# A change to a kernel

A Trainium2 kernel in Tile. Each change is traced through the code before it is run; then its result is given, and at the end why.

## The inputs

From the reference program:

~~~python
D_MODEL = 2048
BATCH = 1
SEQ = 512
DEPTH = 2
GRID_W = 64
CTX_LEN = 256
HEAD_DIM = 128
HALF_DIM = HEAD_DIM // 2
AXIS_FREQS = HEAD_DIM // 4
ROPE_THETA = 10000.0
N_HEADS_A = 8
N_KV_A = 2
N_HEADS_B = 8
N_KV_B = 2
G_A = N_HEADS_A // N_KV_A
G_B = N_HEADS_B // N_KV_B
Q_BLOCK = 128
WINDOW = 128
BAND = Q_BLOCK + 2 * WINDOW
ATTN_SCALE = HEAD_DIM ** -0.5
NEG_INF = -1e30
Q_W = (N_HEADS_A + N_HEADS_B) * HEAD_DIM
KV_A_W = N_KV_A * HEAD_DIM
KV_B_W = N_KV_B * HEAD_DIM
KV_W = 2 * KV_A_W + 2 * KV_B_W
ATTN_WIDTH = Q_W
EVEN_IN = Q_W + KV_W + ATTN_WIDTH
POOL_WIDTH = D_MODEL
POOL_SIZES = (2, 4, 8, 16)
N_POOL_GROUPS = len(POOL_SIZES)
POOL_GROUP = POOL_WIDTH // N_POOL_GROUPS
ODD_IN = 2 * POOL_WIDTH
EPS = 1e-6
N_EVEN = (DEPTH + 1) // 2
N_ODD = DEPTH // 2
DEPTH_2 = 1
SB_HEADS = D_MODEL // (2 * HEAD_DIM)
RET_HEADS = D_MODEL // (2 * HEAD_DIM)
SB_WIDTH = SB_HEADS * HEAD_DIM
RET_WIDTH = RET_HEADS * HEAD_DIM
MIX_WIDTH = SB_WIDTH + RET_WIDTH
RET_CHUNK = 128
def setup_inputs(seed=0):
    out = dict(first_inputs(seed))
    for name, value in second_inputs(seed + 1).items():
        if name != "x":
            out[name + "_2"] = value
    return out
def setup_inputs(seed=0):
    import zlib
    import numpy as np
    out = dict(_drawn_inputs(seed))
    spreads = {}
    factors = {'ev_pre_g': 2.772,
     'ev_post_g': 3.002,
     'ev_q_norm': 8.0,
     'ev_k_norm': 8.0,
     'ev_sink': 8.0,
     'od_post_g': 3.659,
     'norm_gain_2': 4.48,
     'sb_q_gain_2': 8.0,
     'sb_k_gain_2': 8.0,
     'ret_norm_gain_2': 8.0}
    for name, (base, spread) in spreads.items():
        noise = np.random.default_rng([zlib.crc32(name.encode()), seed]).standard_normal(out[name].shape)
        drawn = base * np.exp(spread * noise) if base else spread * noise
        out[name] = __import__('jax').numpy.asarray(drawn.astype(out[name].dtype))
    for name, factor in factors.items():
        out[name] = (out[name] * factor).astype(out[name].dtype)
    return out
~~~

## The kernel

This version passes the check below. Parts that the changes do not touch are left out, as marked.

~~~python
import heapq
from contextlib import ExitStack
import numpy as np
import concourse.bass as bass
import concourse.tile as tile
from concourse import mybir
from concourse._compat import with_exitstack
F32 = mybir.dt.float32
F32R = mybir.dt.float32r
AF = mybir.ActivationFunctionType
ALU = mybir.AluOpType
AX = mybir.AxisListType
PSUM = bass.MemoryType.PSUM
DRAM = bass.MemoryType.DRAM
D = 2048
T = 512
CT = 256
HD = 128
KT = D // 128
# ... lines 20 to 29 left out
    off = 0
# ... lines 31 to 35 left out
def make_consts():
# ... lines 37 to 53 left out
    for g, w in enumerate(POOLS):
        for c, t in enumerate(list(range(8)) + list(range(T - 8, T))):
            lo, hi = max(t - w // 2, 0), min(t + w // 2, T)
# ... lines 57 to 71 left out
class Ticker:
    def __init__(self):
        self.now = 0
# ... lines 75 to 77 left out
        self.rate = 0.0
        self.credit = 0.0
    def at(self, dt, fn):
        self.n += 1
        heapq.heappush(self.q, (self.now + dt, self.n, fn))
    def tick(self):
        self.now += 1
        while self.q and self.q[0][0] <= self.now:
            heapq.heappop(self.q)[2]()
        if self.bg is not None:
            self.credit += self.rate
            while self.credit >= 1:
                self.credit -= 1
                if next(self.bg, None) is None:
                    break
# ... lines 93 to 98 left out
def kernel_body(ctx: ExitStack, tc: tile.TileContext, a):
    nc = tc.nc
    act, dve, pool_e, pe, sp = nc.scalar, nc.vector, nc.gpsimd, nc.tensor, nc.sync
    ctx.enter_context(tc.manual_schedule())
    nc.scalar.preload_act_table_set("natural_log_exp_and_others")
    gp = ctx.enter_context(tc.tile_pool(name="gp", bufs=1))
    wp = ctx.enter_context(tc.tile_pool(name="wp", bufs=3))
    lp = ctx.enter_context(tc.tile_pool(name="lp", bufs=3))
    pp = ctx.enter_context(tc.tile_pool(name="pp", bufs=1, space=PSUM))
    dp = ctx.enter_context(tc.tile_pool(name="dp", bufs=1, space=DRAM))
    g0 = pp.tile([128, 512], F32, name="g0")
    g1 = pp.tile([128, 512], F32, name="g1")
    bs = pp.tile([128, 1024], F32, name="bs")
    bt = pp.tile([128, 1024], F32, name="bt")
    bo = pp.tile([128, 512], F32, name="bo")
    bm = pp.tile([128, 512], F32, name="bm")
    S0, S1, T0, T1 = bs[:, 0:512], bs[:, 512:1024], bt[:, 0:512], bt[:, 512:1024]
    GB = [g0, g1]
    xd = dp.tile([KT, 128, T], F32, name="xd")
    yd = dp.tile([KT, 128, T], F32, name="yd")
    hhi = gp.tile([128, KT, T], F32R, name="hhi")
    hlo = [None] * KT
    vt = gp.tile([128, 384], F32, name="vt")
    cst = gp.tile([128, 706], F32, name="cst")
    ones = gp.tile([128, 128], F32, name="ones")
# ... lines 124 to 126 left out
    modv = gp.tile([128, 7, KT], F32, name="modv")
# ... lines 128 to 133 left out
    ident = cv("ident")
    tk = Ticker()
    def copy_a(out, in_):
        act.activation(out, in_, AF.Copy)
    def sub(out, x, y):
        dve.tensor_tensor(out=out, in0=x, in1=y, op=ALU.subtract)
    def add(out, x, y):
        dve.tensor_tensor(out=out, in0=x, in1=y, op=ALU.add)
    def mul(out, x, y):
        dve.tensor_tensor(out=out, in0=x, in1=y, op=ALU.mult)
    def split(src, hi, lo):
        copy_a(hi, src)
        sub(lo, src, hi)
    def mm3(out, ahi, alo, bhi, blo, start, stop):
        pe.matmul(out, lhsT=ahi, rhs=bhi, start=start, stop=False)
        pe.matmul(out, lhsT=ahi, rhs=blo, start=False, stop=False)
        pe.matmul(out, lhsT=alo, rhs=bhi, start=False, stop=stop)
    def rsqrt_mean(out, in_, n):
        act.activation(out, in_, AF.Ln, bias=eps_c, scale=1.0 / n)
        act.activation(out, out, AF.Exp, scale=-0.5)
    def silu_to(out, src, t1, t2):
        act.activation(t1, src, AF.Abs)
        act.activation(t1, t1, AF.Exp, scale=-1.0)
        act.activation(t1, t1, AF.Ln, bias=one_c)
        dve.scalar_tensor_tensor(out=t2, in0=src, scalar=0.0, in1=t1, op0=ALU.min, op1=ALU.subtract)
        act.activation(t2, t2, AF.Exp)
# ... lines 160 to 166 stand in the diff
            pcs, off = [], 0
# ... lines 168 to 216 stand in the diff
    kvw = ev_w[:, D:D + 1024]
    L1 = []
    def l1(kind, i):
        c0 = {"q": 0, "z": D + 1024, "kA": D, "vA": D + 256, "kB": D + 512, "vB": D + 768}[kind] + 128 * i
        L1.append((kind, i, c0))
# ... lines 222 to 239 left out
        return (h // 8) * 4096 + "qkvz".index(n) * 1024 + (h % 8) * 128
    spec_outer(1, [(kvw, 0, 1024)])
    for _, _, c0 in L1:
# ... lines 243 to 249 stand in the diff
    spec_wout(ev_o)
    spec_outer(1, [(od_w, 0, 512), (od_w, D, 384)])
    for j in L2:
# ... lines 253 to 255 left out
        else:
            c0 = 128 * j[1] + (D if j[0] == "z" else 0)
# ... lines 258 to 265 left out
    def kinner(bank, done):
        for c in range(2):
            hi, lo = feed.take()
# ... lines 269 to 277 left out
    def kouter(nk, width, items, pre):
        for c in range(KT // nk):
            hi, lo = feed.take()
            for kk in range(nk):
                k = c * nk + kk
                pre(k)
                for bank, off in items:
                    s = slice(kk * width + off, kk * width + off + 128)
                    mm3(bank, hi[:, s], lo[:, s], hhi[:, k, :], hlo[k], k == 0, k == KT - 1)
                tk.tick()
    st = ExitStack()
    sg = st.enter_context(tc.tile_pool(name="sg", bufs=1))
# ... lines 290 to 292 left out
    def vload(i, r, src, n, dst=None):
        sp.dma_start(out=vrow[r:r + n, i, :] if dst is None else vrow[r:r + n, i, dst[0]:dst[1]], in_=src)
    r16 = lambda v: v.rearrange("(r c) -> r c", c=128)
    vload(0, 0, r16(a["c"][0]), 16)
    vload(0, 16, r16(a["c_ctx"]), 16)
    vload(0, 32, r16(a["c_2"][0]), 16)
# ... lines 299 to 309 stand in the diff
    vload(1, 0, r16(a["od_mod_b"][0]), 48)
    vload(1, 48, r16(a["b_ada_2"][0]), 48)
# ... lines 312 to 334 left out
    def vcol(i, r, n=1):
        return vt[:, 128 * i + r:128 * i + r + n]
    csil = sg.tile([128, KT, 32], F32, name="csil")
    s1 = sg.tile([128, 48], F32, name="s1")
    s2 = sg.tile([128, 48], F32, name="s2")
    silu_to(sil, vt[:, 0:48], s1, s2)
    dve.memset(csil, 0.0)
    dve.tensor_copy(csil[:, :, 0], sil[:, 0:16])
    dve.tensor_copy(csil[:, :, 1], sil[:, 16:32])
    chi = sg.tile([128, KT, CT], F32R, name="chi")
# ... lines 345 to 384 stand in the diff
        for hf in range(2):
            s = ss.tile([128, 8, 256], F32, tag="slab", name="slab")
            for v in range(2):
                c0 = v * D + 128 * kb
                sp.dma_start(
                    out=s[:, :, 128 * v:128 * v + 128],
                    in_=modw[hf * 1024:(hf + 1) * 1024, c0:c0 + 128].rearrange("(k p) c -> p k c", p=128),
# ... lines 392 to 397 stand in the diff
    def start_gemv(kb):
        hs = slabs.pop(kb)
        for kt in range(16):
            j = kt % 4
# ... lines 402 to 410 left out
    def start_h(kb):
        ev = st2.pop(kb)
        for v in range(2):
            pe.matmul(bm[:, 256 + 2 * v:258 + 2 * v], lhsT=ev[:, 128 * v:128 * v + 128], rhs=cv("sel"), start=True, stop=True)
        ab = sg.tile([128, 4], F32, tag="ab", name="ab", bufs=2)
        dve.tensor_scalar(out=ab[:, 0:2], in0=bm[:, 256:258], scalar1=vcol(0, 48 + kb), scalar2=None, op0=ALU.add)
        dve.tensor_scalar(out=ab[:, 2:4], in0=bm[:, 258:260], scalar1=vcol(0, 64 + kb), scalar2=1.0, op0=ALU.add, op1=ALU.add)
# ... lines 418 to 424 stand in the diff
        hi, lo = feed.take()
        for bank, off in ((g0, 0), (g1, 128), (bo, 256)):
            mm3(bank, hi[:, off:off + 128], lo[:, off:off + 128], hhi[:, k, :], hlo[k], k == 0, k == 15)
# ... lines 428 to 440 stand in the diff
    MODS = {
        "ev_gate": (modw, 2 * D, 0, vcol(0, 48 + 32, 16)),
        "od_shift": (od_mw, 0, 0, vcol(1, 0, 16)),
        "od_scale": (od_mw, D, 0, vcol(1, 16, 16)),
        "od_gate": (od_mw, 2 * D, 0, vcol(1, 32, 16)),
# ... lines 446 to 449 left out
    done_mods = set()
    def mod_stream():
        jobs = [(n, ch, kt) for n in MODI for ch in range(4) for kt in range(16)]
        tiles = {}
# ... lines 454 to 532 stand in the diff
        if norm:
            s = pool.tile([128, T], F32, tag="t3", name="t3")
            act.activation(s, bank, AF.Square)
        mul(t1, bank, cos)
        mul(t2[0:64, :], bank[64:128, :], sin[0:64, :])
        mul(t2[64:128, :], bank[0:64, :], sin[64:128, :])
        if not norm:
            add(t1, t1, t2)
            finish(t1)
            return
        pool_e.tensor_tensor(out=t1, in0=t1, in1=t2, op=ALU.add)
        def later():
            pe.matmul(bm, lhsT=ones, rhs=s, start=True, stop=True)
# ... lines 546 to 552 stand in the diff
    cosg = ap.tile([128, T], F32, name="cosg")
    sing = ap.tile([128, T], F32, name="sing")
    def load_const(t, n):
        o, w = CONSTS[n]
        sp.dma_start(out=t, in_=a["consts"][:, o:o + w])
    def gain_tables(r, rs):
        load_const(cosg, "cos1")
        load_const(sing, "sin1")
        if r is not None:
# ... lines 562 to 569 stand in the diff
            ap.tile([128, T + CT], F32R, tag="khi", name="khi", bufs=2),
            ap.tile([128, T + CT], F32R, tag="klo", name="klo", bufs=2),
# ... lines 572 to 576 left out
    def k_done(h):
        def fin(t):
            if h < 2:
                split(t, kvt[h][0][:, 0:T], kvt[h][1][:, 0:T])
# ... lines 581 to 588 stand in the diff
                pe.transpose(bm[:, 128 * j:128 * j + 128], t[:, 128 * j:128 * j + 128], ident)
            b3 = bm[:, :].rearrange("p (s d) -> p s d", d=128)
            if h < 2:
# ... lines 592 to 604 stand in the diff
        for h in range(2):
            act.activation(jk[:, 0:128], ba[:, 128 * h:128 * h + 128], AF.Square, accum_out=ssk[:, 2 * t + h:2 * t + h + 1])
    rsqrt_mean(ssk, ssk, HD)
    for t in range(2):
        ba, bb = (S0, S1) if t == 0 else (T0, T1)
        kcs = tp.tile([128, 768], F32, tag="p", name="kcs")
        for h in range(4):
# ... lines 612 to 616 left out
            kc[t, h] = kt_
        for h in range(4):
            v = (ba if h < 2 else bb)[:, 256 + 128 * (h % 2):384 + 128 * (h % 2)]
            if h < 2:
# ... lines 621 to 641 stand in the diff
        t2 = pool.tile([128, T], F32, tag="t2", name="t2")
        o = pool.tile([128, T], F32, tag="zs", name="zs")
        silu_to(o, bank, t1, t2)
        zs[h] = o
    qt = {}
    def q_done(h, bank):
        def fin(t):
            qh = ap.tile([128, T], F32R, tag="qh", name="qh", bufs=2)
            ql = ap.tile([128, T], F32R, tag="ql", name="ql", bufs=2)
            split(t, qh, ql)
            qt[h] = (qh, ql)
# ... lines 653 to 657 left out
    def attn(h):
# ... lines 659 to 666 left out
        def scores(j):
# ... lines 668 to 680 left out
            sv = bs[:, n0:768]
# ... lines 682 to 697 left out
        def trans(j):
            p, n0 = pexp.pop(j)
            hf = j // 2
            if j % 2 == 0:
                pts[hf] = (
                    tp.tile([128, 6, 256], F32R, tag="pth", name="pth", bufs=1),
                    tp.tile([128, 6, 256], F32R, tag="ptl", name="ptl", bufs=1),
                )
            ph, pl = pts[hf]
            nb_ = (768 - n0) // 128
            for i in range(nb_):
                pe.transpose(bt[:, 128 * i:128 * i + 128], p[:, n0 + 128 * i:n0 + 128 * i + 128], ident)
            qs = slice(128 * (j % 2), 128 * (j % 2) + 128)
            base = blocks(j)[0] - (0 if isA else hf)
            nx = len(blocks(j))
            tv = bt[:, 0:128 * nb_].rearrange("p (s q) -> p s q", q=128)
            if isA:
                segs = [(0, 6, 0)]
            else:
                segs = [(0, nx, base), (nx, nx + 2, 3)] if base + nx != 3 else [(0, nx + 2, base)]
            for s0, s1_, d0 in segs:
                n = s1_ - s0
                split(tv[:, s0:s1_, :], ph[:, d0:d0 + n, qs], pl[:, d0:d0 + n, qs])
        def pv(hf):
            ph, pl = pts.pop(hf)
            vhi, vlo = kvt[kv][2], kvt[kv][3]
            o = bo[:, 256 * hf:256 * hf + 256]
            if isA:
                todo = [(i, i, 0, 256) for i in range(6)]
            else:
                todo = [(4, 3, 0, 256), (5, 4, 0, 256)]
                for s in range(hf, hf + 3):
                    js = [j for j in (2 * hf, 2 * hf + 1) if s in blocks(j)]
                    c0 = 128 * (js[0] - 2 * hf)
                    todo.append((s, s - hf, c0, c0 + 128 * len(js)))
            for n, (vi, sl, c0, c1) in enumerate(todo):
# ... lines 734 to 750 stand in the diff
        split(vraw[h], kvt[h][2], kvt[h][3])
    tk.rate = 1.0
    for n, (kind, i, c0) in enumerate(L1):
        def done(bank, kind=kind, i=i):
            if kind == "q":
                q_done(i, bank)
            elif kind == "z":
                z_done(i, bank, tp)
            elif kind == "kB":
                rope_prep(bank, cosg, sing, tp, False, k_done(2 + i))
            else:
                v_done(i + (2 if kind == "vB" else 0), bank)
# ... lines 763 to 769 stand in the diff
        wout_kouter(banks)
        lay[0] += 1
# ... lines 772 to 774 left out
        wl = ws.enter_context(tc.tile_pool(name=f"wo{layer}", bufs=1))
        ot = wl.tile([128, KT, T], F32, name="ot") if layer < 3 else None
        xs_ = wl.tile([128, KT, T], F32, name="xs") if layer < 3 else None
        xl = {}
        accs = {}
        def load_x(m):
# ... lines 781 to 793 stand in the diff
            if layer == 1:
                t = xl.pop(m)
                b = [S0, S1][m % 2]
                for j in range(4):
                    pe.transpose(b[:, 128 * j:128 * j + 128], t[:, j, :], ident)
# ... lines 799 to 804 left out
        def evac(m, bank):
# ... lines 806 to 809 left out
            def tmp(n):
                return wl.tile([128, T], F32, tag=n if m else "a" + n, name=n, bufs=1)
# ... lines 812 to 824 left out
        def evac3(m, bank):
# ... lines 826 to 832 left out
            def later():
# ... lines 834 to 838 left out
                if m >= KT - 4:
                    sp.dma_start(out=a["out"][0, :, 128 * m:128 * m + 128].rearrange("(s p) f -> p s f", p=128),
                                 in_=ob[:, :, c:c + 128])
                elif m % 4 == 3:
                    sp.dma_start(out=a["out"][0, :, 128 * (m - 3):128 * m + 128].rearrange("(s p) f -> p s f", p=128), in_=ob)
# ... lines 844 to 850 stand in the diff
            ev(m, b)
        for m in range(3, KT):
# ... lines 853 to 866 left out
        mul(t, t, rb)
        add(t, t, T1)
        rsqrt_mean(nb_, t, D)
        sh, scn = ("od_shift", "od_scale") if layer == 1 else ("ad_shift", "ad_scale")
        def make_h(k):
# ... lines 872 to 879 stand in the diff
            if "dbg" in a:
                sp.dma_start(out=a["dbg"][3 + layer, k], in_=x_)
            mul(v, x_, nb_)
            act.activation(v, v, AF.Identity, bias=mcol(sh, k), scale=mcol(scn, k))
            split(v, hhi[:, k, :], hlo[k])
# ... lines 885 to 891 stand in the diff
    kouter7([(g0, 0), (g1, 128), (S0, 256), (S1, 384), (T0, 512), (T1, 640), (bo, 768)], mk)
    tk.drain()
    ws.close()
    st = ExitStack()
# ... lines 896 to 901 stand in the diff
        if m % 4 == 0:
            plt[g] = (ap.tile([128, 4, T], F32R, tag="plh", name="plh", bufs=2), ap.tile([128, 4, T], F32R, tag="pll", name="pll", bufs=2))
        up = tp.tile([128, T + 16], F32, tag="up", name="up")
# ... lines 905 to 907 left out
        cur = up
        lo, hi = 0, T + 16
        step = 1
        ww = 2
        while ww <= w:
# ... lines 913 to 919 left out
            cur, lo, hi = nx, lo2, hi2
# ... lines 921 to 933 left out
    def z2_done(m, bank):
        t1 = tp.tile([128, T], F32, tag="t1", name="t1")
        t2 = tp.tile([128, T], F32, tag="t2", name="t2")
        o = tp.tile([128, T], F32, tag="zs", name="zs", bufs=5)
# ... lines 938 to 944 left out
    for n, j in enumerate(L2):
        bank = GB[n % 2]
        if j[0] == "p":
            g, i = j[1], j[2]
            if i % 2 == 0:
                wcur = feed.take()
            hi, lo = (w_[:, :].rearrange("p (k c) -> p k c", c=256) for w_ in wcur)
            c = slice(128 * (i % 2), 128 * (i % 2) + 128)
            ph, pl = plt[g]
# ... lines 954 to 960 stand in the diff
        elif j[0] == "u":
            kinner(bank, lambda b, m=j[1]: u_done(m, b))
        else:
            kinner(bank, lambda b, m=j[1]: z2_done(m, b))
# ... lines 965 to 971 stand in the diff
    ap = st.enter_context(tc.tile_pool(name="ap3", bufs=1))
    tp = st.enter_context(tc.tile_pool(name="tp3", bufs=2))
# ... lines 974 to 987 left out
    zs = {}
    def qk_done(nm, h, bank):
        def fin(t):
            hi = ap.tile([128, T], F32R, tag=nm + "h", name=nm + "h", bufs=2)
            lo = ap.tile([128, T], F32R, tag=nm + "l", name=nm + "l", bufs=2)
            split(t, hi, lo)
            qk[nm, h] = (hi, lo)
# ... lines 995 to 997 left out
        s = tp.tile([128, T], F32, tag="t3", name="t3")
        act.activation(s, bank, AF.Square)
        g = gq if nm == "q" else vcol(2, 43)
        def later():
            pe.matmul(bm, lhsT=ones, rhs=s, start=True, stop=True)
            rsqrt_mean(s, bm, HD)
# ... lines 1004 to 1010 stand in the diff
        def later():
            for j in range(4):
                pe.transpose(bm[:, 128 * j:128 * j + 128], t[:, 128 * j:128 * j + 128], ident)
            b3 = bm[:, :].rearrange("p (s d) -> p s d", d=128)
            vh = ap.tile([128, 4, 128], F32R, tag="vh", name="vh", bufs=2)
            vl = ap.tile([128, 4, 128], F32R, tag="vl", name="vl", bufs=2)
            if h >= 8:
                mu = tp.tile([128, 4], F32, tag="mu", name="mu")
                vc = tp.tile([128, 4, 128], F32, tag="t2", name="t2")
                dve.reduce_sum(out=mu, in_=b3, axis=AX.X)
                dve.tensor_scalar(out=mu, in0=mu, scalar1=1.0 / HD, scalar2=None, op0=ALU.mult)
                sub(vc, b3, mu[:, :].unsqueeze(2).to_broadcast([128, 4, 128]))
# ... lines 1023 to 1029 stand in the diff
        kh, kl = qk.pop(("k", h))
        for i in range(4):
            s = slice(128 * i, 128 * i + 128)
            mm3(PS[i], kh[:, s], kl[:, s], qh[:, 128 * i:T], ql[:, 128 * i:T], True, True)
# ... lines 1034 to 1044 left out
    def sb_attn(h):
        d = {}
        def one():
# ... lines 1048 to 1060 left out
        def two():
# ... lines 1062 to 1071 left out
            for ps, c0, c1 in RNG:
                dve.tensor_tensor(out=zl[:, c0:c1], in0=zl[:, c0:c1], in1=ps, op=ALU.subtract)
                act.activation(zl[:, c0:c1], zl[:, c0:c1], AF.Exp)
            mask(zl)
            wh, wl_ = hl()
            split(zl, wh, wl_)
# ... lines 1078 to 1089 stand in the diff
            qk_scores(h)
            lg = float(np.log1p(-np.exp2(-5.0 - (h - 8))))
            dk = ap.tile([128, T], F32, tag="dk", name="dk", bufs=1)
            act.activation(dk, rel, AF.Exp, scale=lg)
# ... lines 1094 to 1100 left out
        def two():
            pv3(h, d["wh"], d["wl"])
            s = tp.tile([128, T], F32, tag="t3", name="t3")
            act.activation(s, bo, AF.Square)
            d["s"] = s
        def three():
# ... lines 1107 to 1119 stand in the diff
        elif n == "v":
# ... lines 1121 to 1136 stand in the diff
        kinner(GB[n % 2], lambda b, nm=nm, h=h: done3(nm, h, b))
    need("ad_gate")
    wout([g0, g1, T1], 3, st.close)
_INS = ["x", "c", "ctx", "c_ctx", "ev_mod_w", "ev_mod_b", "ev_pre_g", "ev_post_g", "ev_w_in", "ev_q_norm", "ev_k_norm",
# ... lines 1141 to 1158 left out
~~~

## The check

Each version is built for the chip and then run in the instruction-level simulator with its race detector on. The run must end, and the outputs must be finite and agree with the reference within bounds. A version can fail by a data race, a semaphore race, a deadlock, NaN or inf, wrong values, a read of memory that it has not written, or a refusal by the build. The simulator fills memory that was never written with NaN and refuses most reads of bytes that still belong to an earlier tile. Tile gives a tile its slot at its first write; tiles of one tag take their slots in the order in which the code first writes them, while other ready work may be reordered; a deadlock over slots is found when the kernel is built.

## Change 1, to the kernel above

~~~diff
--- before.py
+++ after.py
@@ -160,7 +160,7 @@
         mul(out, src, t2)
     specs = []
     def spec_inner(w, c0, k0, nk=8, nc_=128):
-        specs.append((nk * nc_, [(nk, nc_, 0, w[k0 * 128:(k0 + nk) * 128, c0:c0 + nc_])]))
+        specs.append((nk * nc_, [(nk, nc_, 0, w[k0 * 128:(k0 + nk) * 128, c0:c0 + nc_])], None))
     def spec_outer(nk, pieces):
         wtot = sum(n for _, _, n in pieces)
         for k0 in range(0, KT, nk):
@@ -168,49 +168,78 @@
             for w, c0, n in pieces:
                 pcs.append((nk, wtot, off, w[k0 * 128:(k0 + nk) * 128, c0:c0 + n]))
                 off += n
-            specs.append((nk * wtot, pcs))
+            specs.append((nk * wtot, pcs, None))
     class Feed:
         RAW = 4
         AHEAD = 2
         loaded = 0
-        split_n = 0
         cur = 0
         raw = {}
         tiles = {}
-        def load(self, i):
-            n, pcs = specs[i]
-            r = wp.tile([128, 1024], F32, tag="raw", name="raw", bufs=self.RAW)
-            for nk, w, off, src in pcs:
-                sp.dma_start(
-                    out=r[:, 0:nk * w].rearrange("p (k w) -> p k w", w=w)[:, :, off:off + src.shape[1]],
-                    in_=src.rearrange("(k p) c -> p k c", p=128),
-                )
-            self.raw[i] = r
+        split_done = set()
+        def load_more(self):
+            while self.loaded < len(specs):
+                i = self.loaded
+                if i >= self.RAW and i - self.RAW not in self.split_done:
+                    break
+                n, pcs, y0 = specs[i]
+                r = wp.tile([128, 1024], F32, tag="raw", name="raw", bufs=self.RAW)
+                if y0 is not None:
+                    if not (y0 in stored and y0 + 1 in stored):
+                        raise RuntimeError(f"y {y0} not stored")
+                    sp.dma_start(out=r[:, :].rearrange("p (k t) -> p k t", t=T), in_=yd[y0:y0 + 2].rearrange("k p t -> p k t"))
+                else:
+                    for nk, w, off, src in pcs:
+                        sp.dma_start(
+                            out=r[:, 0:nk * w].rearrange("p (k w) -> p k w", w=w)[:, :, off:off + src.shape[1]],
+                            in_=src.rearrange("(k p) c -> p k c", p=128),
+                        )
+                self.raw[i] = r
+                self.loaded += 1
         def do_split(self, i):
-            n = specs[i][0]
+            while i not in self.raw:
+                before = self.loaded
+                self.load_more()
+                assert self.loaded > before, i
+            n, _, y0 = specs[i]
             r = self.raw.pop(i)
-            hi = wp.tile([128, 1024], F32R, tag="whi", name="whi", bufs=self.AHEAD + 1)
-            lo = wp.tile([128, 1024], F32R, tag="wlo", name="wlo", bufs=self.AHEAD + 1)
-            split(r[:, 0:n], hi[:, 0:n], lo[:, 0:n])
-            self.tiles[i] = (hi, lo)
-        def prefetch(self):
+            if y0 is not None:
+                copy_a(hhi[:, y0:y0 + 2, :], r[:, :].rearrange("p (k t) -> p k t", t=T))
+                for j in range(2):
+                    sub(hlo[y0 + j], r[:, T * j:T * j + T], hhi[:, y0 + j, :])
+            else:
+                hi = wp.tile([128, 1024], F32R, tag="whi", name="whi", bufs=self.AHEAD + 1)
+                lo = wp.tile([128, 1024], F32R, tag="wlo", name="wlo", bufs=self.AHEAD + 1)
+                split(r[:, 0:n], hi[:, 0:n], lo[:, 0:n])
+                self.tiles[i] = (hi, lo)
+            self.split_done.add(i)
+        def prefetch(self, now):
+            n = 0
+            i = now
+            while i < len(specs) and n <= self.AHEAD:
+                if specs[i][2] is None:
+                    if i not in self.split_done:
+                        self.do_split(i)
+                    n += 1
+                i += 1
+            self.load_more()
+        def take(self):
             i = self.cur
-            lim = min(len(specs), i + self.AHEAD + 1)
-            while self.split_n < lim:
-                while self.loaded <= self.split_n:
-                    self.load(self.loaded)
-                    self.loaded += 1
-                self.do_split(self.split_n)
-                self.split_n += 1
-            while self.loaded < min(len(specs), self.split_n + self.RAW):
-                self.load(self.loaded)
-                self.loaded += 1
-        def take(self):
-            self.prefetch()
-            i = self.cur
-            self.cur += 1
+            while specs[i][2] is not None:
+                i += 1
+            self.prefetch(i)
+            self.cur = i + 1
             return self.tiles.pop(i)
+        def y_split(self, p):
+            for i in range(self.cur, len(specs)):
+                if specs[i][2] == 2 * p:
+                    self.do_split(i)
+                    return
     feed = Feed()
+    KEEP = 12
+    stored = set()
+    kept = {}
+    lay = [0]
     ev_w, od_w, w2 = a["ev_w_in"][0], a["od_w_in"][0], a["w_in_2"][0]
     ev_o, od_o, w2_o = a["ev_w_out"][0], a["od_w_out"][0], a["w_out_2"][0]
     pw = a["od_pool_w"][0]
@@ -243,7 +272,10 @@
         spec_inner(ev_w, c0, 0)
         spec_inner(ev_w, c0, 8)
     def spec_wout(w):
-        spec_outer(2, [(w, 0, 384)])
+        for p in range(KT // 2):
+            if 2 * p < KEEP:
+                specs.append((2 * T, None, 2 * p))
+            specs.append((768, [(2, 384, 0, w[p * 256:(p + 1) * 256, 0:384])], None))
         for m in range(3, KT):
             spec_inner(w, 128 * m, 0)
             spec_inner(w, 128 * m, 8)
@@ -299,11 +331,12 @@
     vload(0, 48, r16(a["ev_mod_b"][0]), 48)
     vload(0, 96, r16(a["ev_pre_g"][0]), 16)
     vload(0, 112, r16(a["ev_post_g"][0]), 16)
-    srcs = [(a["x"][0], t) for t in range(4)] + [(a["ctx"][0], t) for t in range(2)]
     def load_tok(i):
-        src, t = srcs[i]
+        src, nt = (a["x"][0], 4) if i < 4 else (a["ctx"][0], 2)
+        w = D // nt
+        c0 = w * (i if i < 4 else i - 4)
         x_t = ss.tile([128, D], F32, tag="slab", name="xtok")
-        sp.dma_start(out=x_t, in_=src[t * 128:(t + 1) * 128, :])
+        sp.dma_start(out=x_t[:, :].rearrange("p (t c) -> p t c", c=w), in_=src[:, c0:c0 + w].rearrange("(t p) c -> p t c", p=128))
         return x_t
     sp.dma_start(out=cst[:, 0:706], in_=a["consts"][:, 0:706])
     toks = {i: load_tok(i) for i in range(4)}
@@ -345,40 +378,39 @@
     clo = [None] * KT
     xn = [gp.tile([128, T], F32, tag=f"hl{k}", name=f"xn{k}") for k in range(KT)]
     cn = [sg.tile([128, CT], F32, tag=f"cl{k}", name=f"cn{k}") for k in range(KT)]
-    sq = sg.tile([128, 12], F32, name="sq")
-    rs = sg.tile([128, 6], F32, name="rs")
+    sqx = sg.tile([128, 4, 4], F32, name="sqx")
+    sqc = sg.tile([128, 2, 2], F32, name="sqc")
+    rs = sg.tile([128, 4], F32, name="rs")
     rbc = sg.tile([128, T + CT], F32, name="rbc")
-    def sums(i):
-        for hf in range(2):
-            act.activation(bs, toks[i][:, 1024 * hf:1024 * hf + 1024], AF.Square, accum_out=sq[:, 2 * i + hf:2 * i + hf + 1])
-    def bcast(i0, i1, bank, c0):
-        n = i1 - i0
-        sv = sq[:, 2 * i0:2 * i1].rearrange("p (i t) -> p i t", t=2)
-        add(rs[:, i0:i1], sv[:, :, 0], sv[:, :, 1])
-        rsqrt_mean(rs[:, i0:i1], rs[:, i0:i1], D)
+    def bcast(sq, n, bank, c0):
+        dve.reduce_sum(out=rs[:, 0:n], in_=sq, axis=AX.X)
+        rsqrt_mean(rs[:, 0:n], rs[:, 0:n], D)
         dg = sg.tile([128, 4, 128], F32, tag="dg", name="dg")
-        for i in range(i0, i1):
-            dve.tensor_scalar(out=dg[:, i - i0, :], in0=ident, scalar1=rs[:, i:i + 1], scalar2=None, op0=ALU.mult)
+        for i in range(n):
+            dve.tensor_scalar(out=dg[:, i, :], in0=ident, scalar1=rs[:, i:i + 1], scalar2=None, op0=ALU.mult)
         pe.matmul(bank[:, 0:128 * n], lhsT=ones, rhs=dg[:, 0:n, :], start=True, stop=True)
-        dve.tensor_copy(rbc[:, c0:c0 + 128 * n], bank[:, 0:128 * n])
-    for i in range(4):
-        sums(i)
-    bcast(0, 4, T0, 0)
-    tbanks = [g0, g1, bo, T1]
-    for k in range(KT):
-        b = tbanks[k % 4]
-        for i in range(4):
-            pe.transpose(b[:, 128 * i:128 * i + 128], toks[i][:, 128 * k:128 * k + 128], ident)
-        mul(xn[k], b, rbc[:, 0:T])
-    for i in (4, 5):
-        toks[i] = load_tok(i)
-        sums(i)
-    bcast(4, 6, T0, T)
-    for k in range(KT):
-        b = tbanks[k % 4]
-        for i in range(2):
-            pe.transpose(b[:, 128 * i:128 * i + 128], toks[4 + i][:, 128 * k:128 * k + 128], ident)
-        mul(cn[k], b[:, 0:CT], rbc[:, T:T + CT])
+        copy_a(rbc[:, c0:c0 + 128 * n], bank[:, 0:128 * n])
+    tbanks = [g0, g1, bo, T1, S0, S1]
+    nbk = 0
+    for i in range(6):
+        nt = 4 if i < 4 else 2
+        w = D // nt
+        x_t = toks.pop(i)
+        sq = (sqx if i < 4 else sqc)[:, :, i if i < 4 else i - 4]
+        for t in range(nt):
+            act.activation(bt[:, 0:w] if w > 512 else T0, x_t[:, w * t:w * t + w], AF.Square, accum_out=sq[:, t:t + 1])
+        for j in range(w // 128):
+            k = (w // 128) * (i if i < 4 else i - 4) + j
+            b = tbanks[nbk % 6] if i < 4 else [g0, g1, bo, S0, S1][nbk % 5]
+            nbk += 1
+            for t in range(nt):
+                pe.transpose(b[:, 128 * t:128 * t + 128], x_t[:, w * t + 128 * j:w * t + 128 * j + 128], ident)
+            dve.tensor_copy(xn[k] if i < 4 else cn[k], b[:, 0:128 * nt])
+        if i + 4 < 6:
+            toks[i + 4] = load_tok(i + 4)
+        if i == 3:
+            bcast(sqx, 4, bm, 0)
+    bcast(sqc, 2, bm, T)
     modw = a["ev_mod_w"][0]
     def load_slab(kb):
         hs = []
@@ -392,6 +424,7 @@
                 )
             hs.append(s)
         return hs
+    feed.load_more()
     slabs = {0: load_slab(0)}
     slabs[1] = load_slab(1)
     st2 = {}
@@ -418,7 +451,8 @@
         dve.tensor_scalar(out=ab[:, 2:4], in0=ab[:, 2:4], scalar1=vcol(0, 96 + kb), scalar2=None, op0=ALU.mult)
         for src, hi, lo, n, v, pl, tag in ((xn, hhi, hlo, T, 0, gp, "hl"), (cn, chi, clo, CT, 1, sg, "cl")):
             t = sg.tile([128, T], F32, tag="ht", name="ht", bufs=2)
-            act.activation(t[:, 0:n], src[kb], AF.Identity, bias=ab[:, v:v + 1], scale=ab[:, 2 + v:3 + v])
+            mul(t[:, 0:n], src[kb], rbc[:, (0 if v == 0 else T):(T if v == 0 else T + CT)])
+            act.activation(t[:, 0:n], t[:, 0:n], AF.Identity, bias=ab[:, v:v + 1], scale=ab[:, 2 + v:3 + v])
             lo[kb] = pl.tile([128, n], F32R, tag=f"{tag}{kb}", name=f"{tag}{kb}")
             split(t[:, 0:n], hi[:, kb, :], lo[kb])
     def start_mm(k):
@@ -428,13 +462,12 @@
         for bank, tt, off in ((S0, 0, 0), (S1, 0, 512), (T0, 1, 0), (T1, 1, 512)):
             s = slice(128 * tt, 128 * tt + 128)
             mm3(bank, chi[:, k, s], clo[k][:, s], hi[:, off:off + 512], lo[:, off:off + 512], k == 0, k == 15)
-    for kb in range(KT + 2):
+    for kb in range(KT + 1):
         if kb < KT:
             start_gemv(kb)
-        if kb >= 2:
-            start_mm(kb - 2)
-        if kb < KT:
             start_h(kb)
+        if kb >= 1:
+            start_mm(kb - 1)
     st.close()
     MODI = {"ev_gate": 0, "od_shift": 1, "od_scale": 2, "od_gate": 3, "ad_shift": 4, "ad_scale": 5, "ad_gate": 6}
     od_mw, ad_mw = a["od_mod_w"][0], a["w_ada_2"][0]
@@ -454,79 +487,102 @@
         def load(i):
             n, ch, kt = jobs[i]
             w, c0, _, _ = MODS[n]
-            s = lp.tile([128, 512], F32, tag="ms", name="ms", bufs=2)
+            s = lp.tile([128, 512], F32, tag="ms", name="ms", bufs=4)
             sp.dma_start(out=s, in_=w[kt * 128:(kt + 1) * 128, c0 + 512 * ch:c0 + 512 * ch + 512])
             tiles[i] = s
-        load(0)
+        def fin1(n, ch, acc):
+            for j in range(4):
+                pe.matmul(bm[32 * j:32 * j + 32, 0:128], lhsT=ones[:, 0:32], rhs=acc[:, 128 * j:128 * j + 128], start=True, stop=True)
+            me = lp.tile([128, 128], F32, tag="mev", name="mev", bufs=1)
+            dve.tensor_copy(me, bm[:, 0:128])
+            return me
+        def fin2(n, ch, me):
+            bias = MODS[n][3]
+            pe.transpose(bm[:, 128:256], me, ident)
+            add(modv[:, MODI[n], 4 * ch:4 * ch + 4], bm[:, 128:256].rearrange("p (j r) -> p j r", r=32)[:, :, 0],
+                bias[:, 4 * ch:4 * ch + 4])
+            if ch == 3:
+                mv = modv[:, MODI[n], :]
+                if n == "ev_gate":
+                    mul(mv, mv, vcol(0, 112, 16))
+                elif n == "od_gate":
+                    mul(mv, mv, vcol(1, 112, 16))
+                elif n == "od_scale":
+                    dve.scalar_tensor_tensor(out=mv, in0=mv, scalar=1.0, in1=vcol(1, 96, 16), op0=ALU.add, op1=ALU.mult)
+                elif n == "ad_scale":
+                    dve.scalar_tensor_tensor(out=mv, in0=mv, scalar=1.0, in1=vcol(2, 16, 16), op0=ALU.add, op1=ALU.mult)
+                done_mods.add(n)
+        PRE = 3
+        for i in range(PRE):
+            load(i)
+        pend = None
         for i, (n, ch, kt) in enumerate(jobs):
-            if i + 1 < len(jobs):
-                load(i + 1)
+            if i + PRE < len(jobs):
+                load(i + PRE)
             s = tiles.pop(i)
             w, c0, so, bias = MODS[n]
             sc = sil[:, so + kt:so + kt + 1]
             if kt == 0:
-                acc = lp.tile([128, 512], F32, tag="macc", name="macc", bufs=1)
+                acc = lp.tile([128, 512], F32, tag="macc", name="macc", bufs=2)
                 dve.tensor_scalar(out=acc, in0=s, scalar1=sc, scalar2=None, op0=ALU.mult)
             else:
                 dve.scalar_tensor_tensor(out=acc, in0=s, scalar=sc, in1=acc, op0=ALU.mult, op1=ALU.add)
+            if pend is not None and kt == 5:
+                pend = (pend[0], pend[1], fin1(*pend))
+            if pend is not None and kt == 8:
+                fin2(*pend)
+                pend = None
+            if kt == 15:
+                pend = (n, ch, acc)
             yield True
-            if kt == 15:
-                for j in range(4):
-                    pe.matmul(bm[32 * j:32 * j + 32, 0:128], lhsT=ones[:, 0:32], rhs=acc[:, 128 * j:128 * j + 128], start=True, stop=True)
-                me = lp.tile([128, 128], F32, tag="mev", name="mev", bufs=1)
-                dve.tensor_copy(me, bm[:, 0:128])
-                yield True
-                pe.transpose(bm[:, 128:256], me, ident)
-                add(modv[:, MODI[n], 4 * ch:4 * ch + 4], bm[:, 128:256].rearrange("p (j r) -> p j r", r=32)[:, :, 0],
-                    bias[:, 4 * ch:4 * ch + 4])
-                if ch == 3:
-                    mv = modv[:, MODI[n], :]
-                    if n == "ev_gate":
-                        mul(mv, mv, vcol(0, 112, 16))
-                    elif n == "od_gate":
-                        mul(mv, mv, vcol(1, 112, 16))
-                    elif n == "od_scale":
-                        dve.scalar_tensor_tensor(out=mv, in0=mv, scalar=1.0, in1=vcol(1, 96, 16), op0=ALU.add, op1=ALU.mult)
-                    elif n == "ad_scale":
-                        dve.scalar_tensor_tensor(out=mv, in0=mv, scalar=1.0, in1=vcol(2, 16, 16), op0=ALU.add, op1=ALU.mult)
-                    done_mods.add(n)
-                yield True
+        me = fin1(*pend)
+        yield True
+        fin2(pend[0], pend[1], me)
+        yield True
     tk.bg = mod_stream()
     def need(*names):
         while not all(n in done_mods for n in names):
             next(tk.bg)
     def mcol(n, m):
         return modv[:, MODI[n], m:m + 1]
-    stored = set()
-    lay = [0]
     def store_y(k, yt):
+        if k >= KEEP:
+            kept[k] = yt
+            return
         sp.dma_start(out=yd[k], in_=yt)
         if "dbg" in a:
             sp.dma_start(out=a["dbg"][lay[0], k], in_=yt)
         stored.add(k)
     def wout_kouter(banks):
-        yl = {}
-        def load(k):
-            assert k in stored, k
-            t = lp.tile([128, T], F32, tag="yl", name="yl", bufs=2)
-            sp.dma_start(out=t, in_=yd[k])
-            yl[k] = t
-        def sp_(k):
-            if k < KT:
-                t = yl.pop(k)
-                split(t, hhi[:, k, :], hlo[k])
-        load(0), load(1)
-        sp_(0)
-        load(2)
-        sp_(1)
-        def pre(k):
-            if k + 3 < KT:
-                load(k + 3)
-            sp_(k + 2)
         rate, tk.rate = tk.rate, 0.0
-        kouter(2, 384, [(b, 128 * i) for i, b in enumerate(banks)], pre)
+        items = [(b, 128 * i) for i, b in enumerate(banks)]
+        def ysplit(k):
+            if k >= KT:
+                return
+            if k < KEEP:
+                if k % 2 == 0:
+                    feed.y_split(k // 2)
+            else:
+                split(kept.pop(k), hhi[:, k, :], hlo[k])
+        for k in range(4):
+            ysplit(k)
+        for p in range(KT // 2):
+            hi, lo = feed.take()
+            for kk in range(2):
+                k = 2 * p + kk
+                for bank, off in items:
+                    s = slice(kk * 384 + off, kk * 384 + off + 128)
+                    mm3(bank, hi[:, s], lo[:, s], hhi[:, k, :], hlo[k], k == 0, k == KT - 1)
+                tk.tick()
+            ysplit(2 * p + 4)
+            ysplit(2 * p + 5)
         tk.rate = rate
         stored.clear()
+    ytags = [None]
+    def y_tile(k):
+        if k >= KEEP:
+            return ap.tile([128, T], F32, tag=ytags[0][k - KEEP], name="yk", bufs=1)
+        return tp.tile([128, T], F32, tag="y", name="y", bufs=1)
     def rope_prep(bank, cos, sin, pool, norm, finish):
         t1 = pool.tile([128, T], F32, tag="t1", name="t1")
         t2 = pool.tile([128, T], F32, tag="t2", name="t2")
@@ -546,7 +602,7 @@
             rsqrt_mean(s, bm, HD)
             mul(t1, t1, s)
             finish(t1)
-        tk.at(1, later)
+        tk.at(2, later)
     st = ExitStack()
     ap = st.enter_context(tc.tile_pool(name="ap", bufs=1))
     tp = st.enter_context(tc.tile_pool(name="tp", bufs=2))
@@ -562,8 +618,8 @@
             dve.tensor_scalar(out=cosg, in0=cosg, scalar1=vcol(2, r), scalar2=None, op0=ALU.mult)
             dve.tensor_scalar(out=sing, in0=sing, scalar1=vcol(2, rs), scalar2=None, op0=ALU.mult)
     gain_tables(41, 45)
-    kraw = {h: ap.tile([128, T + CT], F32, name=f"kraw{h}") for h in (2, 3)}
-    vraw = {h: ap.tile([128, 6, 128], F32, name=f"vraw{h}") for h in (2, 3)}
+    kraw = {h: ap.tile([128, T + CT], F32, tag=f"kraw{h}", name=f"kraw{h}") for h in (2, 3)}
+    vraw = {h: ap.tile([128, 6, 128], F32, tag=f"vraw{h}", name=f"vraw{h}") for h in (2, 3)}
     kvt = {}
     def kv_alloc(h):
         kvt[h] = [
@@ -581,8 +637,8 @@
             else:
                 copy_a(kraw[h][:, 0:T], t)
         return fin
-    def v_done(h, bank):
-        t = tp.tile([128, T], F32, tag="t1", name="t1")
+    def v_done(h, bank, tag="t1"):
+        t = tp.tile([128, T], F32, tag=tag, name="t1")
         copy_a(t, bank)
         def later():
             for j in range(4):
@@ -592,13 +648,12 @@
                 split(b3, kvt[h][2][:, 0:4, :], kvt[h][3][:, 0:4, :])
             else:
                 copy_a(vraw[h][:, 0:4, :], b3)
-        tk.at(1, later)
+        tk.at(2, later)
     rope_prep(g0, cosg, sing, tp, True, k_done(0))
     rope_prep(g1, cosg, sing, tp, True, k_done(1))
-    tk.tick()
-    v_done(0, bo)
+    v_done(0, bo, "zs")
     ssk = ap.tile([128, 4], F32, name="ssk")
-    jk = tp.tile([128, T], F32, tag="t3", name="jk")
+    jk = tp.tile([128, T], F32, tag="y", name="jk", bufs=1)
     kc = {}
     for t in range(2):
         ba, bb = (S0, S1) if t == 0 else (T0, T1)
@@ -621,21 +676,22 @@
                 split(v, kvt[h][2][:, 4 + t, :], kvt[h][3][:, 4 + t, :])
             else:
                 copy_a(vraw[h][:, 4 + t, :], v)
-    def ctx_k():
-        for h in range(4):
-            b = S0 if h < 2 else S1
-            for t in range(2):
-                o = 256 * (h % 2) + 128 * t
-                pe.transpose(b[:, o:o + 128], kc[t, h], ident)
-            s = b[:, 256 * (h % 2):256 * (h % 2) + 256]
-            if h < 2:
-                kg = tp.tile([128, T], F32, tag="t3", name="t3")
-                dve.tensor_scalar(out=kg[:, 0:256], in0=s, scalar1=vcol(2, 41), scalar2=None, op0=ALU.mult)
-                split(kg[:, 0:256], kvt[h][0][:, T:T + CT], kvt[h][1][:, T:T + CT])
-            else:
-                copy_a(kraw[h][:, T:T + CT], s)
-    tk.at(2, ctx_k)
-    tk.at(3, lambda: gain_tables(40, 44))
+    def ctx_k(h):
+        b = S0 if h < 2 else S1
+        for t in range(2):
+            o = 256 * (h % 2) + 128 * t
+            pe.transpose(b[:, o:o + 128], kc[t, h], ident)
+        v = b[:, 256 * (h % 2):256 * (h % 2) + 256]
+        if h < 2:
+            kg = tp.tile([128, T], F32, tag="t3", name="t3")
+            dve.tensor_scalar(out=kg[:, 0:256], in0=v, scalar1=vcol(2, 41), scalar2=None, op0=ALU.mult)
+            split(kg[:, 0:256], kvt[h][0][:, T:T + CT], kvt[h][1][:, T:T + CT])
+        else:
+            copy_a(kraw[h][:, T:T + CT], v)
+    for h in range(4):
+        tk.at(2 + h, lambda h=h: ctx_k(h))
+    tk.at(1, lambda: gain_tables(40, 44))
+    ytags[0] = ["kraw2", "vraw2", "kraw3", "vraw3"]
     zs = {}
     def z_done(h, bank, pool):
         t1 = pool.tile([128, T], F32, tag="t3", name="t3")
@@ -734,17 +790,19 @@
                 mm3_t = (o[:, c0:c1], vhi[:, vi, :], vlo[:, vi, :], ph[:, sl, c0:c1], pl[:, sl, c0:c1])
                 mm3(*mm3_t, n == 0, n == len(todo) - 1)
         def fin():
-            y = tp.tile([128, T], F32, tag="y", name="y", bufs=1)
+            y = y_tile(h)
             mul(y, bo, zs.pop(h))
             store_y(h, y)
         b0 = 3
         tk.at(b0, lambda: scores(0))
-        tk.at(b0 + 2, lambda: (scores(1), trans(0)))
-        tk.at(b0 + 4, lambda: (scores(2), trans(1)))
-        tk.at(b0 + 5, lambda: pv(0))
-        tk.at(b0 + 6, lambda: (scores(3), trans(2)))
-        tk.at(b0 + 8, lambda: trans(3))
-        tk.at(b0 + 9, lambda: (pv(1), fin()))
+        tk.at(b0 + 2, lambda: scores(1))
+        tk.at(b0 + 3, lambda: trans(0))
+        tk.at(b0 + 4, lambda: scores(2))
+        tk.at(b0 + 5, lambda: trans(1))
+        tk.at(b0 + 6, lambda: scores(3))
+        tk.at(b0 + 7, lambda: (pv(0), trans(2)))
+        tk.at(b0 + 9, lambda: trans(3))
+        tk.at(b0 + 11, lambda: (pv(1), fin()))
     def kv_switch(h):
         kv_alloc(h)
         split(kraw[h], kvt[h][0], kvt[h][1])
@@ -763,7 +821,7 @@
             if kind == "q" and i == 7:
                 tk.at(2, lambda: gain_tables(None, None))
             if kind == "kB":
-                tk.at(3, lambda: kv_switch(2 + i))
+                tk.at(6, lambda: kv_switch(2 + i))
         kinner(GB[n % 2], done)
     need("ev_gate")
     def wout(banks, layer, close):
@@ -781,13 +839,13 @@
             if m >= KT:
                 return
             if layer == 1:
-                t = lp.tile([128, 4, 128], F32, tag="yl", name="yl", bufs=2)
+                t = wl.tile([128, 4, 128], F32, tag="yl", name="yl", bufs=2)
                 sp.dma_start(out=t, in_=a["x"][0, :, 128 * m:128 * m + 128].rearrange("(s p) c -> p s c", p=128))
                 xl[m] = t
             elif layer == 2:
                 sp.dma_start(out=xs_[:, m, :], in_=xd[m])
             else:
-                t = lp.tile([128, T], F32, tag="yl", name="yl", bufs=2)
+                t = wl.tile([128, T], F32, tag="yl", name="yl", bufs=2)
                 sp.dma_start(out=t, in_=xd[m])
                 xl[m] = t
         def x_ready(m):
@@ -844,7 +902,7 @@
             if m == KT - 1:
                 later()
             else:
-                tk.at(1, later)
+                tk.at(2, later)
         ev = evac if layer < 3 else evac3
         load_x(0), load_x(1)
         for m, b in enumerate(banks):
@@ -872,8 +930,8 @@
             if k >= KT:
                 return
             x_ = xs_[:, k, :]
-            u = wl.tile([128, T], F32, tag="s1", name="u", bufs=1)
-            v = wl.tile([128, T], F32, tag="s2", name="v", bufs=1)
+            u = wl.tile([128, T], F32, tag=["s1", "s3"][k % 2], name="u", bufs=1)
+            v = wl.tile([128, T], F32, tag=["s2", "s4"][k % 2], name="v", bufs=1)
             mul(u, ot[:, k, :], rb)
             add(x_, x_, u)
             sp.dma_start(out=xd[k], in_=x_)
@@ -885,7 +943,9 @@
         return ws, make_h
     def kouter7(items, mk):
         mk(0), mk(1)
+        rate, tk.rate = tk.rate, 0.0
         kouter(1, 896, items, lambda k: mk(k + 2))
+        tk.rate = rate
     tk.rate = 1.0
     ws, mk = wout([g0, g1, bm], 1, st.close)
     tk.rate = 1.35
@@ -896,6 +956,7 @@
     ap = st.enter_context(tc.tile_pool(name="ap2", bufs=1))
     tp = st.enter_context(tc.tile_pool(name="tp2", bufs=2))
     plt = {}
+    ytags[0] = ["yk0", "yk1", "yk2", "yk3"]
     def u_done(m, bank):
         g = m // 4
         w = POOLS[g]
@@ -954,7 +1015,7 @@
             for k in range(4):
                 mm3(bank, hi[:, k, c], lo[:, k, c], ph[:, k, :], pl[:, k, :], k == 0, k == 3)
             m = 4 * g + i
-            y = tp.tile([128, T], F32, tag="y", name="y", bufs=1)
+            y = y_tile(m)
             dve.scalar_tensor_tensor(out=y, in0=bank, scalar=vcol(2, m), in1=zs2.pop(m), op0=ALU.mult, op1=ALU.mult)
             store_y(m, y)
             tk.tick()
@@ -965,7 +1026,7 @@
     need("od_gate")
     ws, mk = wout([S0, S1, T1], 2, st.close)
     tk.rate = 1.0
-    kouter7([(g0, 0), (S0, 128), (g1, 256), (S1, 384), (T0, 512), (T1, 640), (bo, 768)], mk)
+    kouter7([(S1, 0), (T1, 128), (T0, 256), (bo, 384), (g0, 512), (g1, 640), (S0, 768)], mk)
     tk.drain()
     ws.close()
     st = ExitStack()
@@ -1004,7 +1065,7 @@
             t = tp.tile([128, T], F32, tag="t1", name="t1")
             dve.scalar_tensor_tensor(out=t, in0=bank, scalar=g, in1=s, op0=ALU.mult, op1=ALU.mult)
             fin(t)
-        tk.at(1, later)
+        tk.at(2, later)
     def v3_done(h, bank):
         t = tp.tile([128, T], F32, tag="t1", name="t1")
         copy_a(t, bank)
@@ -1023,7 +1084,7 @@
                 b3 = vc
             split(b3, vh, vl)
             vv[h] = (vh, vl)
-        tk.at(1, later)
+        tk.at(2, later)
         (sb_attn if h < 8 else ret_attn)(h)
     def qk_scores(h):
         qh, ql = qk.pop(("q", h))
@@ -1078,12 +1139,12 @@
             d.update(wh=wh, wl=wl_)
         def three():
             pv3(h, d["wh"], d["wl"])
-            y = tp.tile([128, T], F32, tag="y", name="y", bufs=1)
+            y = y_tile(h)
             mul(y, bo, zs.pop(h))
             store_y(h, y)
-        tk.at(2, one)
-        tk.at(6, two)
-        tk.at(10, three)
+        tk.at(3, one)
+        tk.at(7, two)
+        tk.at(11, three)
     def ret_attn(h):
         d = {}
         def one():
@@ -1107,13 +1168,13 @@
             s = d["s"]
             pe.matmul(bm, lhsT=ones, rhs=s, start=True, stop=True)
             rsqrt_mean(s, bm, HD)
-            y = tp.tile([128, T], F32, tag="y", name="y", bufs=1)
+            y = y_tile(h)
             dve.scalar_tensor_tensor(out=y, in0=bo, scalar=vcol(2, 32 + h - 8), in1=s, op0=ALU.mult, op1=ALU.mult)
             mul(y, y, zs.pop(h))
             store_y(h, y)
-        tk.at(2, one)
-        tk.at(5, two)
-        tk.at(7, three)
+        tk.at(3, one)
+        tk.at(6, two)
+        tk.at(8, three)
     def done3(n, h, b):
         if n == "z":
             z_done(h, b, tp)
@@ -1121,16 +1182,13 @@
             v3_done(h, b)
         else:
             qk_done(n, h, b)
-    done3("q", 0, g0)
-    done3("k", 0, g1)
-    tk.tick()
-    done3("q", 1, S0)
-    done3("k", 1, S1)
-    tk.tick()
-    done3("z", 0, bo)
     v_hold = tp.tile([128, T], F32, tag="vhold", name="vhold", bufs=1)
-    copy_a(v_hold, T1)
-    v3_done(0, T0)
+    v3_done(0, g0)
+    copy_a(v_hold, g1)
+    done3("q", 0, S1)
+    done3("k", 0, T0)
+    done3("z", 0, S0)
+    tk.at(3, lambda: (done3("q", 1, T1), done3("k", 1, bo)))
     for n, (nm, h) in enumerate(L3):
         if n == 2:
             v3_done(1, v_hold)
~~~

### Trace

1. Hunks in order.
- `specs` entries gain a third field; `Feed` is rewritten: tag `raw` (4 slots) also carries `yd` pairs, split into `hhi`, `hlo`; `KEEP = 12`, `kept`.
- `spec_wout` interleaves y entries with 768-wide weight entries.
- `load_tok` loads column slabs; squares go to `T0` or `bt`; `xn`, `cn` are raw; `rbc` is built through `bm`.
- `feed.load_more()` early; `start_h` multiplies by `rbc`; `start_mm` lags by 1.
- `mod_stream`: `ms` 4 slots, `macc` 2, `fin1`/`fin2` deferred, on `bm`.
- `store_y`, `wout_kouter`, `y_tile`, `ytags`.
- `later` delays 1 to 2; `kraw`/`vraw` tags; `v_done` tag; `jk` on tag `y`.
- `ctx_k(h)` at 2+h; `gain_tables(40, 44)` from 3 to 1.
- `attn` ticks; `kv_switch` at 6; `yl` moves to `wl`; `make_h` tags `s1`..`s4`; `kouter7` rate 0.
- Layer 2 `ytags`; second `kouter7` banks permuted; layer 3 delays; `done3` start reordered.

2. Startup slabs. i=0..3: nt=4, w=512, k=4i+j, j=0..3. `x_t[:, 512t+128j : +128]` is token block t, feature 128k; its transpose fills `b[:, 128t:]`, and `xn[k]` receives all 512 columns. i=4,5: nt=2, w=1024, k=8(i-4)+j, 0..15; `cn[k]` receives 256 columns. `sqx[:, t, i]` is written for all 16 pairs before `bcast(sqx, 4, bm, 0)` at i==3, and `reduce_sum` over X sums over i, the full 2048 features. `sqc` likewise, 4 pairs. The square's output `bt[:, 0:1024]` covers T1, and T1 is dropped from the bank list for i≥4. `start_h` reads `rbc[:, 0:512]` and `rbc[:, 512:768]`, both written. `start_mm(kb-1)` follows `start_h(kb-1)`; kb=16 gives k=15.

3. Does the load-ahead reach a y entry before it is stored? Entry i loads only if `i - self.RAW` is in `split_done`. Let s be the first y entry (y0=0): s, s+2, ..., s+10 are y0=0..10; s+1, ..., s+11, s+12, s+13 are weights. `take` at c=s-6 splits to s-4, so entry s loads then, needing 0,1 stored. At c=s-4: s+1, s+2 (y 2,3). At c=s-3: s+3. At c=s-2: splits s+1, so s+4 waits on y entry s, which splits only in `wout_kouter`. Three `kinner` calls before the end, heads 0..3 must be stored; L1's order is left out, though 16 heads precede it. Inside `wout_kouter`: `y_split(0)`, `y_split(1)` split s, s+2 (cur=s); p=0's `take` then loads to s+7 or beyond (y 4..7); `y_split(2)` finds s+4; y 10,11 (s+10) loads after `y_split(3)`, at the `take` of p=2 (or p=1's successor). Late stores would raise `y {y0} not stored`; whether all twelve are stored by then depends on the left-out lines before `wout_kouter(banks)`. The old `assert k in stored` needed k=2 at entry and k=15 at step 12.

4. Slots of `raw`: entry i is written only after entry i-4 is split in program order, so at most four are live and the four slots suffice. `whi`/`wlo`: `prefetch` counts three weight entries from the current one, equal to `AHEAD + 1` slots. `hhi[:, k]` is rewritten only in `wout_kouter`, two pairs ahead of its matmuls; k=12,13 split after p=4, k=14,15 after p=5, all before p=6.

5. `kept`. Now `kept.pop(14)`, `pop(15)` come after p=5, 12 ticks in. The last `fin` is at b0+11=14 ticks after `attn(15)` is called. Without a drain that could be a KeyError; the lines are left out.

6. Tag reuse in layer 1. y12 takes `kraw2`, y13 `vraw2`, y14 `kraw3`, y15 `vraw3`. `kraw[3]` is last read in `kv_switch(3)`, which heads 12..15 need before their attention, so it precedes these writes. `vraw` is 6×128×4 = 3072 B, y is 2048 B: fits. In layer 3 `ytags` keeps `yk0..3`, in `ap3`, adding 8 KiB there; `lp` grows by `ms` +4 KiB, `macc` +2 KiB, less `yl` 4 KiB. The total cannot be formed.

7. `mod_stream`. `fin1` at kt=5 copies `bm[:, 0:128]` to `me` at once; `fin2` at kt=8 transposes and reads in one call, so other `bm` users between them do no harm. `macc` chunk c is read at kt=5 of c+1, and c+2 writes later: two slots suffice. `ms`: 3 ahead plus the current one is 4. The tail `fin1(*pend)` has a three-field `pend` from kt=15.

8. Does `gain_tables(40, 44)` at tick 1 overwrite tables still needed? `mul(t1, bank, cos)` and the `sin` products are emitted inside `rope_prep` itself for both kA heads; `later` uses only `s`, `t1`. `ctx_k` uses `vcol(2, 41)`. Closed.

9. Slots in `tp` (2 per tag where the tile sets no `bufs=`) at layer 1 start. Two `rope_prep` calls hold both `t1` and both `t3` until tick 2; hence `v_done(0, bo, "zs")` and `jk` on `y`. At tick 2 the queue order is rope 0, rope 1, v, `ctx_k(0)`, so `kg` on `t3` follows the releases. The first `kinner` result arrives after ticks whose count is left out. `ctx_k(h)` writes S0/S1 through tick 5, after the direct reads of `ba`, `bb`; the first `scores(0)` comes 3 ticks after a q result, later still.

10. `attn` order. `trans(0)` at +3 writes `pts[0]`, `trans(1)` +5, then `pv(0)` precedes `trans(2)` in the same tuple, freeing the single `pth`. Tag `p`: `scores(2)` at +4 follows `trans(0)`; `scores(3)` at +6 follows `trans(1)`: two live. The span grows from 9 to 11 ticks; overlap with the next head on `bo` needs `fin` at 14 before the next `pv(0)` at 10 plus the head spacing, so spacing of at least 4 ticks, which q and z per head probably exceed.

11. Layer 3 bank map. Old: offsets 0 q0, 128 q1, 256 k0, 384 k1, 512 v0, 640 v1, 768 z0. New: 0 S1, 128 T1, 256 T0, 384 bo, 512 g0, 640 g1, 768 S0. Reads: q0 S1, k0 T0, z0 S0, v0 g0, hold g1, q1 T1, k1 bo. All match.

12. Are T1 and bo overwritten before tick 3? `v3_done(0, g0)` queues `one` at 3 first, ahead of the q1/k1 lambda. `one` runs `qk_scores(0)`, which pops q0, k0, set at tick 2 by their `later`. It writes `PS[i]` over `qh[:, 128i:T]`; `PS` is left out. If it covers T1, q1 is lost before its square is read. Widths 512, 384, 256, 128 pack into three banks, and the permutation leaves S0, S1, T0 to the immediate reads and T1, bo to the deferred ones, which fits three banks, but the line is unseen. q1's `bank` is read again at tick 5, k1's `bo` at 5, before `three` writes `bo` at 11.

13. Tags at that start. `t1`: v0's `t` live to tick 2; `z_done`'s uses of `t3` come while q0's and k0's `s` hold both `t3` slots until tick 2. `z_done` has `t1 = pool.tile(..., tag="t3")`, and `silu_to` writes it at once. So `t3` gets q0's `s`, k0's `s`, then z0's `t1`, three live with `tp3` at `bufs=2`. The old code ticked before `done3("z", 0, bo)`, which ran the `later` of k1 and q1 and freed both slots; that `tk.tick()` is gone.

14. Following it: the Abs on ScalarE needs the slot of q0's `s`, released after `rsqrt_mean(s, bm, HD)` and the `scalar_tensor_tensor` in `later`, both emitted at tick 2. Under `tc.manual_schedule()` those ScalarE instructions stand behind the Abs; the Trainium skill, "PSUM — Partial Sum Buffer", states that ScalarE's queue is strict FIFO. The Abs waits on a release that waits on instructions behind it. Only a reordering of the `later` work ahead of the Abs would break the cycle, and the builder's freedom under the manual schedule is not printed.

15. Weighing. Steps 3, 5 and 12 rest on unseen lines. Step 14 rests on printed lines: three live `t3` tiles against two slots, met at build time before any value is computed. Forecast: a slot deadlock at z0's `silu_to` in layer 3.

Verdict before the run: it deadlocks (chance of passing: 30 in 100).

### Result

The version deadlocked.

~~~text
DeadlockException: Deadlock detected!
Tile t3_13908 (needed by I-13911, InstActivation from kernel.py::155) is waiting for a slot of tag 't3' (without tag= or offset=, a tile's tag is its name) of pool 'tp3' (bufs=2); all of that tag's slots are held by t3_13904, t3_13906.
Tile raw_13921 (needed by I-13922, InstDMACopy from kernel.py::193) is waiting for a slot of tag 'raw' (without tag= or offset=, a tile's tag is its name) of pool 'wp' (bufs=4); all of that tag's slots are held by raw_13763, raw_13799, raw_13835, raw_13862.
If the tiles on a line above must be live at the same time, raise bufs= for their tag or give some of them another tag.
  line 1213, in kernel: with tile.TileContext(nc) as tc:
~~~

## Trying a fix

Steps 13 and 14 found it: `t3_13908`, written by the Abs at line 155, is z0's scratch; `t3_13904` and `t3_13906` are the squares of q0 and k0. `raw_13921` likely waits behind it. `z_done` can stop needing `t3`; reordering would leave later z results exposed.

~~~diff
--- before.py
+++ after.py
@@ -695,8 +695,7 @@
     zs = {}
     def z_done(h, bank, pool):
-        t1 = pool.tile([128, T], F32, tag="t3", name="t3")
         t2 = pool.tile([128, T], F32, tag="t2", name="t2")
         o = pool.tile([128, T], F32, tag="zs", name="zs")
-        silu_to(o, bank, t1, t2)
+        silu_to(o, bank, t2, t2)
         zs[h] = o
     qt = {}
~~~

Every step of `silu_to` reads its scratch elementwise at the place it writes, so one `t2` tile serves both arguments, and q0 and k0 keep both `t3` slots until tick 2. No tile is added. A z result arriving between ticks 3 and 5, while q1 and k1 hold `t3`, is covered too. Risks left: a q or k result in that window, since `L3` and `kinner` are partly unseen, and `PS` covering `T1`. Passing is likelier than not. Chance of passing: 74 in 100.

The patched version passed the check.

The run confirms that z0 was the third claim on `t3`; nothing ran on a chip. The patch cures the fault: `z_done` no longer writes `t3`, and it gives up its separate scratch tile for both layers that call it. That "reordering would leave later z results exposed" is a guess at `L3` and `kinner`. The patch touches no line of `raw`, and the message's second wait is gone as well, so that wait followed from the first.

## Why change 1 failed

The rule, from the message: tiles of one tag that must be live together need that many slots. Before the change the two `tk.tick()` calls, with `later` one tick away, emitted the last reader of each `s` before z0 was handled. The build stops while the instructions are being ordered, so no program exists and nothing reaches a chip.

The trace in hindsight. Steps 13 and 14 decided it. The result settles step 14's doubt: `later` was not moved ahead of the activation. Step 3 overstates one count: by its own indices heads 0 and 1 must be stored three `kinner` calls before the end, and heads 2 and 3 only two calls before it. Its entry s+1 loads one `take` earlier than it says, at c=s-5, where s-3 is split. Step 4 is wrong that `hhi[:, k]` is rewritten only in `wout_kouter`: `make_h` rewrites it too, with `split(v, hhi[:, k, :], hlo[k])`. Steps 3, 5, 9, 10 and 12 rested on left-out lines. The patched version changes only `z_done` and passes, so neither the `RuntimeError` of step 3 nor the KeyError of step 5 occurs, and the slots and orders of steps 9 and 10 hold in it. Step 12's doubt is settled as well: q1 and k1 are still taken from `T1` and `bo` at tick 3, behind `one`, and read again at tick 5, and the values agree, so `one` does not spoil them.

To carry over. When a change removes a tick, lengthens a deferred callback or moves a write ahead of one, take each first write of a tag, count the earlier tiles of that tag whose last reader is not yet emitted, add the new tile, and compare with `bufs`. Include scratch tiles that other helpers take on the same tag.
